# A change to a kernel

A Trainium2 kernel in raw Bass. Each change is traced through the code before it is run; then its result is given, and at the end why.

## The inputs

From the reference program:

~~~python
D_MODEL = 1024
BATCH = 1
SEQ = 256
DEPTH = 2
CHUNK = 64
PLE_DIM = 256
RMS_EPS = 1e-6
LRU_WIDTH = D_MODEL // 2
LRU_BLOCKS = 8
LRU_BLOCK = LRU_WIDTH // LRU_BLOCKS
CONV_WIDTH = 4
LRU_C = 8.0
ATT_HEADS = 8
ATT_HEAD_DIM = 64
ATT_WIDTH = ATT_HEADS * ATT_HEAD_DIM
IDX_HEADS = 8
IDX_DIM = 64
MAX_TOP_K = 256
Q_BLOCK = 128
N_BUCKETS = 32
MAX_DISTANCE = 128
EV_SPLIT = (LRU_WIDTH, LRU_WIDTH, ATT_WIDTH, ATT_WIDTH, ATT_WIDTH, IDX_HEADS * IDX_DIM, IDX_DIM, IDX_HEADS)
EV_IN = LRU_WIDTH * 2 + ATT_WIDTH * 3 + IDX_HEADS * IDX_DIM + IDX_DIM + IDX_HEADS
EV_OUT = LRU_WIDTH + ATT_WIDTH
RET_HEADS = 8
RET_QK_DIM = D_MODEL // RET_HEADS
RET_V_DIM = 2 * D_MODEL // RET_HEADS
RET_QK_WIDTH = RET_HEADS * RET_QK_DIM
RET_V_WIDTH = RET_HEADS * RET_V_DIM
OD_SPLIT = (RET_QK_WIDTH, RET_QK_WIDTH, RET_V_WIDTH, RET_V_WIDTH)
OD_IN = 2 * RET_QK_WIDTH + 2 * RET_V_WIDTH
ROPE_BASE = 10000.0
GN_EPS = 1e-5
N_GROUPS = 4
EXPERTS_PER_GROUP = 8
TOP_K_EXPERTS = 2
~~~

The reference program's inputs, by name, type and shape:

~~~text
x: float32 [1, 256, 1024]
p: float32 [2, 1, 256, 256]
rel_bias: float32 [32, 8]
mix_norm_g: float32 [2, 1024]
ffn_norm_g: float32 [2, 1024]
ple_norm_g: float32 [2, 1024]
ev_w_in: float32 [1, 1024, 3144]
ev_conv_w: float32 [1, 4, 512]
ev_conv_b: float32 [1, 512]
ev_lru_wa: float32 [1, 8, 64, 64]
ev_lru_ba: float32 [1, 512]
ev_lru_wx: float32 [1, 8, 64, 64]
ev_lru_bx: float32 [1, 512]
ev_lru_lambda: float32 [1, 512]
ev_q_norm_g: float32 [1, 64]
ev_k_norm_g: float32 [1, 64]
ev_w_out: float32 [1, 1024, 1024]
od_w_in: float32 [1, 1024, 6144]
od_gn_g: float32 [1, 2048]
od_w_out: float32 [1, 2048, 1024]
moe_w_group: float32 [2, 1024, 4]
moe_w_expert: float32 [2, 1024, 32]
moe_w_gate: float32 [2, 32, 1024, 512]
moe_w_up: float32 [2, 32, 1024, 512]
moe_w_down: float32 [2, 32, 512, 1024]
ple_w_up: float32 [2, 256, 1024]
ple_w_gate: float32 [2, 1024, 1024]
~~~

## The kernel

This version passes the check below. Parts that the changes do not touch are left out, as marked.

~~~python
from contextlib import ExitStack
import concourse.bass as bass
from concourse import mybir
ALU = mybir.AluOpType
ACT = mybir.ActivationFunctionType
F32 = mybir.dt.float32
I32 = mybir.dt.int32
AX = mybir.AxisListType.X
ds = bass.ds
P = 128
D = 1024
KD = D // P
S = 256
NT = S // P
BLK = 512
SLOT = KD * BLK
NSLOT = 6
NH = 8
HD = 64
CH = 64
TOPK = 64
NE = 32
NG = 4
EPG = NE // NG
FF = 512
KF = FF // P
PAIRS = 2 * S
NARROW = 64
WIDE = S
PADDED = PAIRS + WIDE
VD = 256
EPS = 1e-6
GN_EPS = 1e-5
GELU_C = 0.7978845608028654
BANKS = 8
VECS = 82
KEPT = 4 * P + PAIRS + 2 * NE + EPG + NH + VECS
REL0 = S - 1
MASK = -1.0e30
TAKEN = -3.0e38
OUTSIDE = -1.0e38
class Loads:
    def __init__(self):
        self.order = ["iq", "q", "xa", "k", "ga", "v", "out0", "out1"]
        self.moe = []
        self.expert_blocks(0)
        self.order += ["gate0_0", "gate0_1"]
        self.order += ["rq0", "rq1", "rk0", "rk1"] + [f"rv{c}" for c in range(4)] + [f"rg{c}" for c in range(4)]
        self.order += [f"rout{c}" for c in range(4)]
        self.expert_blocks(1)
        self.order += ["gate1_0", "gate1_1"]
    def expert_blocks(self, l):
        self.moe.append(len(self.order))
        self.order += ["expert", "expert", f"up{l}"] + ["expert"] * (3 * (NE - 1) + 1)
    def number(self, name):
        return self.order.index(name)
def pe_jobs():
    jobs = []
    xt = lambda w: [f"{w}_{c}" for c in range(4)]
    moe = lambda l: (xt(f"ffnT{l}") + [f"route{l}", f"up{l}_00", f"up{l}_01", f"count{l}", f"offset{l}",
                                       f"up{l}_10", f"up{l}_11"] + [f"sort{l}_{m}" for m in range(KD)]
                     + [f"wT{l}_{t}" for t in range(NT)])
    after = lambda l: ([f"comb{l}_{t}{n}" for t in range(2) for n in range(2)]
                       + xt(f"hT{l}") + [f"gate{l}_{t}{n}" for t in range(2) for n in range(2)])
    jobs += xt("mixT0") + ["iq0", "iq1", "ikw", "bias"]
    jobs += ["q0", "q1"] + [f"dots{t}_{c}" for t in range(NT) for c in range(4)] + ["qn0", "qn1", "xa0", "xa1"]
    jobs += ["k0", "k1", "kn0", "kn1", "ga0", "ga1"] + [f"lru{m}" for m in range(4)]
    jobs += ["v0"] + [f"logit{t}_{c}" for t in range(NT) for c in range(4)] + ["v1"]
    jobs += [f"out_{t}{n}" for t in range(2) for n in range(2)]
    jobs += ["probT00_0", "probT00_1", "probT10_0", "probT10_1", "probT11_0", "probT11_1", "pv0", "pv1"]
    jobs += moe(0) + after(0)
    jobs += xt("mixT1")
    for w in ("rq", "rk"):
        for c in range(2):
            jobs += [f"{w}{c}_{t}" for t in range(NT)]
            jobs += [f"{w}T{c}_{t}" for t in range(NT)]
    jobs += [f"rv{c}_{t}" for c in range(4) for t in range(NT)]
    for hd in range(NH + 1):
        jobs += [f"ret{hd}"] if hd < NH else []
        jobs += [f"ro{hd - 1}"] if hd else []
    for c in range(5):
        jobs += [f"rg{c}_{t}" for t in range(NT)] if c < 4 else []
        jobs += [f"yT{c - 1}_{t}" for t in range(NT)] if c else []
    jobs += [f"rout_{t}{n}" for t in range(2) for n in range(2)]
    jobs += moe(1) + after(1)
    return jobs
def banks_of(jobs):
    bank, turn, used = {}, {}, [0] * BANKS
    following = spare = 0
# ... lines 90 to 97 left out
        bank[name], turn[name] = b, used[b]
    return bank, turn
def trunk(nc, x, ple_norm_g, ev_w_in, ev_w_out, od_w_in, od_w_out, moe_w_gate, moe_w_up, moe_w_down, ple_w_up,
          ple_w_gate, l_kept, l_bias, l_index, l_lru, l_route, l_p, c_rope, c_decay, out):
    loads = Loads()
    JOBS = pe_jobs()
    assert len(set(JOBS)) == len(JOBS)
    BANK, TURN = banks_of(JOBS)
    bias_scratch = nc.dram_tensor("bias_scratch", (NH, BLK), F32).ap()
    y_sorted = nc.dram_tensor("y_sorted", (PADDED, D), F32).ap()
    bias_copies = nc.dram_tensor("bias_copies", (P, NH * BLK), F32).ap()
    with ExitStack() as ctx:
        def sb(name, shape, dt=F32):
            return ctx.enter_context(nc.sbuf_tensor(name, shape, dt))
        def sem(name):
            return ctx.enter_context(nc.semaphore(name))
# ... lines 114 to 118 left out
        arena = sb("arena", [P, 18720])
        kept = sb("kept", [P, KEPT])
        cmain = kept[:, 0:4 * P + PAIRS]
        ident, before, ones, headmean = (cmain[:, i * P:(i + 1) * P] for i in range(4))
# ... lines 123 to 126 left out
        neghalf = small[:, 2 * NE + EPG:2 * NE + EPG + NH]
# ... lines 128 to 131 left out
        ggn = vecs[:, 32:48]
# ... lines 133 to 147 left out
        ps = ctx.enter_context(nc.psum_tensor("ps", [P, BANKS, 512], F32))
        def view(off, *dims, base=arena):
            n = 1
            for d in dims:
                n *= d
            assert base is not arena or off + n <= 18720, off + n
            v = base[:, off:off + n]
            names = "abcd"[:len(dims)]
            if len(dims) == 1:
                return v
            return v.rearrange(f"p ({' '.join(names)}) -> p {' '.join(names)}", **dict(zip(names, dims)))
        xT2 = xT[:, :, :].rearrange("p k s -> p (k s)")
        def slot(n, k, cols):
            return ring[:, n % NSLOT, :].rearrange("p (k n) -> p k n", k=k, n=cols) if k * cols == SLOT \
                else ring[:, n % NSLOT, 0:k * cols].rearrange("p (k n) -> p k n", k=k)
        R = 0
        xc, thr, thg, aa, tz, gsq = (view(R + 1024 * i, 4, S) for i in range(6))
# ... lines 165 to 181 left out
        lruw = view(o, 2, 4, P); o += 1024
        v_t = view(0, NT, 512, base=xn)
        iqT = view(1024, 4, S, base=xn)
        ybT = view(0, 4, S, base=xT2)
        o = 0
        rkT = view(o, 2, NH, S); o += 4096
        yT = view(0, 2 * KD, S)
        rotd = view(o, 2, 512); o += 1024
        rv = view(o, NT, NH * VD); o += 4096
        ro = view(o, NT, NH * VD); o += 4096
        decay = view(o, NH, S); o += 2048
        rope = view(o, NT, 2, P); o += 512
        inner = view(o, 3, 384); o += 1152
# ... lines 195 to 228 left out
        bank_read = sem("bank_read")
        lamexp_ready, lamabs_ready = sem("lamexp_ready"), sem("lamabs_ready")
        pads_zero = sem("pads_zero")
        conv_ready = sem("conv_ready")
        z_ready, az_ready = sem("z_ready"), sem("az_ready")
        gelu_in, gelu_tanh = sem("gelu_in"), sem("gelu_tanh")
        usq_ready, uroot_ready, uinv_ready = sem("usq_ready"), sem("uroot_ready"), sem("uinv_ready")
        ya_ready = sem("ya_ready")
        max_ready, exp_ready, probs_ready = sem("max_ready"), sem("exp_ready"), sem("probs_ready")
        h_ready = sem("h_ready")
        rlog_ready, rexp_ready = sem("rlog_ready"), sem("rexp_ready")
        assign_ready = sem("assign_ready")
        info_ready, sorter_ready, pos_ready, wm_ready = (sem("info_ready"), sem("sorter_ready"), sem("pos_ready"),
# ... lines 242 to 248 left out
        rot_parts, rot_ready = sem("rot_parts"), sem("rot_ready")
        inner_ready = sem("inner_ready")
        gn_ready, gn_root = sem("gn_ready"), sem("gn_root")
        gtanh_ready, gtanh_used, ret_y_ready = sem("gtanh_ready"), sem("gtanh_used"), sem("ret_y_ready")
        ro_ready = sem("ro_ready")
        def bank(name):
            return ps[:, BANK[name], :]
        def full(eng, name):
            eng.wait_ge(bank_full[BANK[name]], TURN[name])
        def emptied(name, ins):
            ins.then_inc(bank_free[BANK[name]], 1)
        def taken(eng, name):
            eng.wait_ge(bank_free[BANK[name]], TURN[name])
        class Steps:
            def __init__(self, eng, sem):
                self.eng, self.sem, self.n = eng, sem, 0
            def __call__(self, ins):
                self.n += 1
                ins.then_inc(self.sem, 1)
            def sync(self):
                self.eng.wait_ge(self.sem, self.n)
        def bc(ap, axis, shape):
            return ap.unsqueeze(axis).to_broadcast(shape)
        even = ev_w_in[0].rearrange("(k p) n -> p k n", p=P)
        oddw = od_w_in[0].rearrange("(k p) n -> p k n", p=P)
        COL = {"xa": 0, "ga": 512, "q": 1024, "k": 1536, "v": 2048, "iq": 2560}
        IK = 3072
# ... lines 276 to 278 left out
        RELEASE = {"iq": "iq1", "q": "q1", "xa": "xa1", "k": "k1", "ga": "ga1", "v": "v1", "out0": "out_11",
# ... lines 280 to 287 left out
        def _(sync):
# ... lines 289 to 317 left out
            def plain(n):
                slot_free(n)
                dst, src = source(loads.order[n])
                k, cols = dst.shape[1], dst.shape[2]
                sync.dma_start(slot(n, k, cols), src).then_inc(landed[n % NSLOT], 16)
            def expert(l, n, kind, e):
                w = (eg, eu, ed)[kind][l]
                dst = slot(n, KD, BLK) if kind < 2 else slot(n, KF, D)
                sync.dma_start(dst.unsqueeze(1), w[:, ds(e, 1), :, :]).then_inc(landed[n % NSLOT], 16)
# ... lines 327 to 376 left out
        def _(pe):
            next_job = [0]
            def begin(name):
                j = next_job[0]
                assert JOBS[j] == name, (JOBS[j], name)
                next_job[0] += 1
                if TURN[name] > 1:
                    pe.wait_ge(bank_free[BANK[name]], TURN[name] - 1)
                return bank(name)
            def end(name, ins):
                ins.then_inc(bank_full[BANK[name]], 1)
            def arrived(name):
                n = loads.number(name)
                pe.wait_ge(landed[n % NSLOT], 16 * (n // NSLOT + 1))
                return n
            def transposes(name, sources, base=0):
                b = begin(name)
                for i, src in enumerate(sources):
                    ins = nc.tensor.transpose(b[:, i * P:(i + 1) * P], src, ident)
                end(name, ins)
            def features(names, w, rhs):
                for half, name in enumerate(names):
                    b = begin(name)
                    for i in range(2):
                        m = 2 * half + i
                        for k in range(KD):
                            ins = nc.tensor.matmul(b[:, i * S:(i + 1) * S], w[:, k, m * P:(m + 1) * P], rhs[:, k, :],
                                                   start=k == 0, stop=k == KD - 1)
                    end(name, ins)
            def tokens(names, w, first=0):
                for t, name in enumerate(names, first):
                    b = begin(name)
                    for k in range(KD):
                        ins = nc.tensor.matmul(b, xT[:, k, t * P:(t + 1) * P], w[:, k, :], start=k == 0,
                                               stop=k == KD - 1)
                    end(name, ins)
            def rows(name, lhs, blocks, kper, tiles=range(NT)):
                part = held_rows(name, tiles, kper)
                for i, blk in enumerate(blocks):
                    part(lhs, blk, i * kper, kper * len(blocks))
# ... lines 417 to 432 left out
            def norm_transposes(name, count, src):
                for c in range(4):
                    if c == 0:
                        pe.wait_ge(*count)
                    transposes(f"{name}_{c}", [src[:, t, k * P:(k + 1) * P] for k in (2 * c, 2 * c + 1)
                                               for t in range(NT)])
# ... lines 439 to 469 left out
            def head_means(names, srcs):
                for i, (name, src) in enumerate(zip(names, srcs)):
                    b = begin(name)
                    taken(pe, src)
                    end(name, nc.tensor.matmul(b, headmean, sq[:, i, :], start=True, stop=True))
# ... lines 475 to 523 left out
            def moe(l):
# ... lines 525 to 535 left out
                def embed(t):
                    rows(f"up{l}", lambda k, t: pT[:, l, k, t * P:(t + 1) * P], [f"up{l}"], 2, (t,))
                embed(0)
                pe.wait_ge(assign_ready, l + 1)
                A = assign[:, 2].rearrange("p t g e -> p t (g e)")
# ... lines 541 to 595 left out
                    def chunks(width, nc_):
                        for c in range(nc_):
                            for k in range(KF):
                                ins = nc.tensor.transpose(ps[:, 4 + c, k * width:(k + 1) * width],
                                                          hid[0:width, c, k * P:(k + 1) * P],
                                                          ident[0:width, 0:width])
                        ins.then_inc(turned_full, 1)
# ... lines 603 to 626 left out
                def step(s, n, it, parity):
                    gate_up(n, it, s, parity)
                    turn(s - 1)
                    down_of(n + 2, it, s - 1)
# ... lines 631 to 651 left out
                for c in range(4):
                    taken(pe, f"hT{l}_{c}")
                rows(f"gate{l}", lambda k, t: xT[:, k, t * P:(t + 1) * P], [f"gate{l}_0", f"gate{l}_1"], 4)
            moe(0)
            norm_transposes("mixT1", (xn_ready, NT * 3), xn_t)
            for c in range(4):
                taken(pe, f"mixT1_{c}")
            for i, w in enumerate(("rq", "rk")):
                for c in range(2):
                    tokens([f"{w}{c}_{t}" for t in range(NT)], slot(arrived(f"{w}{c}"), KD, BLK))
                    for t in range(NT):
                        n = 4 * i + 2 * c + t
                        pe.wait_ge(rot_ready, n + 1)
                        transposes(f"{w}T{c}_{t}", [rotd[:, n % 2, j * P:(j + 1) * P] for j in range(4)])
            for c in range(4):
                tokens([f"rv{c}_{t}" for t in range(NT)], slot(arrived(f"rv{c}"), KD, BLK))
            for w in ("rq", "rk"):
                for c in range(2):
                    for t in range(NT):
                        taken(pe, f"{w}T{c}_{t}")
            for c in range(4):
                for t in range(NT):
                    taken(pe, f"rv{c}_{t}")
            for hd in range(NH + 1):
                if hd < NH:
                    b = begin(f"ret{hd}")
                    nc.tensor.matmul(b[:, 0:S], rkT[:, 1, hd, 0:P], rkT[:, 0, hd, :], start=True, stop=True)
                    end(f"ret{hd}", nc.tensor.matmul(b[:, S:S + P], rkT[:, 1, hd, P:S], rkT[:, 0, hd, P:S],
                                                     start=True, stop=True))
                if hd:
                    g = hd - 1
                    b = begin(f"ro{g}")
                    pe.wait_ge(inner_ready, g + 1)
                    e = slice(g * VD, (g + 1) * VD)
                    nc.tensor.matmul(b[:, 0:VD], inner[:, g % 3, 0:P], rv[:, 0, e], start=True, stop=True)
                    nc.tensor.matmul(b[:, VD:2 * VD], inner[:, g % 3, P:S], rv[:, 0, e], start=True, stop=False)
                    end(f"ro{g}", nc.tensor.matmul(b[:, VD:2 * VD], inner[:, g % 3, S:S + P], rv[:, 1, e],
                                                   start=False, stop=True))
            for c in range(5):
                if c < 4:
                    tokens([f"rg{c}_{t}" for t in range(NT)], slot(arrived(f"rg{c}"), KD, BLK))
                if c:
                    for t in range(NT):
                        pe.wait_ge(ret_y_ready, 2 * (c - 1) + t + 1)
                        transposes(f"yT{c - 1}_{t}", [ro[:, t, (4 * (c - 1) + j) * P:(4 * (c - 1) + j + 1) * P]
                                                     for j in range(4)])
            for c in range(4):
                for t in range(NT):
                    taken(pe, f"yT{c}_{t}")
            rows("rout", lambda k, t: yT[:, k, t * P:(t + 1) * P], [f"rout{c}" for c in range(4)], 4)
            moe(1)
            assert next_job[0] == len(JOBS)
        @block.scalar
        def _(act):
            a = Steps(act, act_step)
            sc = nc.scalar
            def load(dst, src, s):
                act.dma_start(dst, src).then_inc(s, 16)
# ... lines 710 to 712 left out
            def norm(i, ready):
                for t in range(NT):
                    act.wait_ge(*ready(t))
                    sc.activation(xn[:, t * D:(t + 1) * D], h[:, t, :], ACT.Square,
                                  accum_out=nrm[:, t:t + 1]).then_inc(sumsq_ready, 1)
            def copy_out(name, dst, src, scale=1.0):
                full(act, name)
                emptied(name, sc.activation(dst, src, ACT.Copy, scale=scale))
            def gained(name, g, c):
                full(act, name)
                for i in range(2):
                    ins = sc.activation(xT[:, 2 * c + i, :], bank(name)[:, i * S:(i + 1) * S], ACT.Identity,
                                        scale=g[:, 2 * c + i:2 * c + i + 1])
                emptied(name, ins)
# ... lines 727 to 733 left out
            act.wait_ge(lamabs_ready, 1)
            sc.activation(sp[:, 1, :], sp[:, 0, :], ACT.Exp, scale=-1.0).then_inc(lamexp_ready, 1)
            for i in range(2):
                copy_out(f"iq{i}", iqT[:, 2 * i:2 * i + 2, :].rearrange("p m s -> p (m s)"), bank(f"iq{i}"))
# ... lines 738 to 742 left out
            def raw_and_square(name, which, i):
                full(act, name)
                a(sc.activation(qkT[:, which, 2 * i:2 * i + 2, :].rearrange("p m s -> p (m s)"), bank(name), ACT.Copy))
                emptied(name, sc.activation(sq[:, i, :], bank(name), ACT.Square))
# ... lines 747 to 757 left out
            def roots(first):
                for i in range(2):
                    act.wait_ge(qms_ready, first + i + 1)
                    sc.activation(rsq[:, i, :], rsq[:, i, :], ACT.Sqrt).then_inc(qstd_ready, 1)
            roots(0)
            act.wait_ge(pads_zero, 1)
# ... lines 764 to 781 left out
            act.wait_ge(gelu_in, 1)
            sc.activation(gsq, gsq, ACT.Tanh, scale=GELU_C).then_inc(gelu_tanh, 1)
            act.wait_ge(bias_stored, 16)
            act.wait_ge(z_ready, 1)
            a(sc.activation(aa, thr, ACT.Exp, scale=-1.0))
            sc.activation(tz, thr, ACT.Tanh).then_inc(az_ready, 1)
            act.wait_ge(usq_ready, 1)
            sc.activation(tz, tz, ACT.Sqrt, scale=2.0).then_inc(uroot_ready, 1)
            copy_out("v0", v_t[:, 0, :], bank("v0"))
            for t in range(NT):
                act.wait_ge(max_ready, t + 1)
                for hd in range(NH):
                    sc.activation(lgt[t][:, hd, :], lgt[t][:, hd, :], ACT.Exp, bias=soft[:, 0, t, hd:hd + 1],
                                  accum_out=soft[:, 1, t, hd:hd + 1]).then_inc(exp_ready, 1)
            copy_out("v1", v_t[:, 1, :], bank("v1"))
# ... lines 797 to 803 left out
            def moe(l):
# ... lines 805 to 807 left out
                act.wait_ge(rlog_ready, 2 * l + 1)
                sc.activation(r8[:, 0, :, 0:NG], r8[:, 0, :, 0:NG], ACT.Exp).then_inc(rexp_ready, 1)
                for t in range(NT):
                    if t == 1:
                        act.wait_ge(rlog_ready, 2 * l + 2)
                        sc.activation(r1[:, 5, :], r1[:, 5, :], ACT.Exp).then_inc(rexp_ready, 1)
                    for half in range(2):
                        name = f"up{l}_{t}{half}"
# ... lines 816 to 828 left out
                def gate_tanh(e):
                    count = act.value_load(counts[0:1, ds(e, 1)], min_val=0, max_val=S)
                    def chunks(dst, src):
                        if not (isinstance(e, int) and e == 0):
                            act.wait_ge(hid_ready, NE * l + e)
                        act.wait_ge(gate_full, NE * l + 1 + e)
                        sc.activation(dst, src, ACT.Tanh, scale=0.5).then_inc(tanh_done, 1)
                    with act.If(count > NARROW):
                        chunks(th, ps[:, 0:2, :])
                    with act.Else():
                        chunks(th[0:NARROW, 0, :], ps[0:NARROW, 0, :])
# ... lines 840 to 842 left out
                    def before():
                        if not (isinstance(e, int) and e == 0):
                            act.wait_ge(y_stored, 32 * NE * l + e * 32)
                        act.wait_ge(y_full, NE * l + 1 + e)
# ... lines 847 to 896 left out
            norm(2, lambda t: (h_ready, NT * 2 + t + 1))
            act.wait_ge(h_ready, NT * 3)
            act.dma_start(decay, c_decay).then_inc(odd_loaded, 16)
            act.dma_start(rope, c_rope).then_inc(odd_loaded, 16)
            for c in (1, 3):
                gained(f"mixT1_{c}", gmix[:, 1, :], c)
            for i, w in enumerate(("rq", "rk")):
                for c in range(2):
                    for t in range(NT):
                        copy_out(f"{w}T{c}_{t}", rkT[:, i, 4 * c:4 * c + 4, t * P:(t + 1) * P],
                                 bank(f"{w}T{c}_{t}").rearrange("p (h s) -> p h s", h=4))
            for c in range(4):
                for t in range(NT):
                    copy_out(f"rv{c}_{t}", rv[:, t, c * 512:(c + 1) * 512], bank(f"rv{c}_{t}"))
            for n in range(8):
                if n >= 2:
                    act.wait_ge(gtanh_used, n - 1)
                name = f"rg{n // 2}_{n % 2}"
                full(act, name)
                sc.activation(rota[:, n % 2, 0, :], bank(name), ACT.Tanh, scale=0.5).then_inc(gtanh_ready, 1)
            moe(1)
        @block.vector
        def _(dve):
            v = Steps(dve, dve_step)
            ve = nc.vector
            def normalise(i):
                dve.wait_ge(sumsq_ready, NT * (i + 1))
                ve.tensor_scalar(nrm[:, 2:4], nrm[:, 0:2], 1.0 / D, EPS, ALU.mult, ALU.add).then_inc(ms_ready, 1)
                dve.wait_ge(rstd_ready, i + 1 + i // 2)
                for t in range(NT):
                    ve.tensor_scalar(xn[:, t * D:(t + 1) * D], h[:, t, :], nrm[:, 2 + t:3 + t], None,
                                     ALU.mult).then_inc(xn_ready, 1)
            def gained(name, g, c):
                full(dve, name)
                for i in range(2):
                    ins = ve.tensor_scalar(xT[:, 2 * c + i, :], bank(name)[:, i * S:(i + 1) * S],
                                           g[:, 2 * c + i:2 * c + i + 1], None, ALU.mult)
                    if i == 0:
                        v(ins)
                emptied(name, ins)
            def add_rows(name, i):
                for t in range(NT):
                    for half in range(2):
                        job = f"{name}_{t}{half}"
                        hh = h[:, t, half * 512:(half + 1) * 512]
                        full(dve, job)
                        emptied(job, ve.tensor_tensor(hh, hh, bank(job), ALU.add))
                        taken(dve, job)
                    dve.sem_inc(h_ready, 1)
# ... lines 946 to 1052 left out
                    ins.then_inc(z_ready, 1)
            dve.wait_ge(conv_ready, 4)
            v(ve.scalar_tensor_tensor(out=thg, in0=thg, scalar=1.0, in1=xc, op0=ALU.add, op1=ALU.mult))
            dve.wait_ge(gelu_tanh, 1)
            v(ve.scalar_tensor_tensor(out=gaT, in0=gsq, scalar=1.0, in1=gaT, op0=ALU.add, op1=ALU.mult))
            dve.wait_ge(az_ready, 1)
            ve.tensor_scalar(thr, tz, 1.0, None, ALU.add).then_inc(usq_ready, 1)
            dve.wait_ge(uroot_ready, 1)
            v(ve.scalar_tensor_tensor(out=thg, in0=tz, scalar=0.5, in1=thg, op0=ALU.mult, op1=ALU.mult))
            v.sync()
            dve.wait_ge(uinv_ready, 1)
            v(ve.tensor_tensor(thg, thg, thr, ALU.mult))
            v.sync()
            for m in range(4):
                v(ve.tensor_tensor_scan(xc[:, m, :], aa[:, m, :], thg[:, m, :], 0.0, ALU.mult, ALU.add))
            v.sync()
            for m in range(4):
                ve.scalar_tensor_tensor(out=gaT[:, m, :], in0=xc[:, m, :], scalar=0.5, in1=gaT[:, m, :],
                                        op0=ALU.mult, op1=ALU.mult).then_inc(ya_ready, 1)
            dve.wait_ge(ya_ready, 4)
            for t in range(NT):
# ... lines 1074 to 1087 left out
                v.sync()
                ve.tensor_scalar(soft[:, 0, t, :], soft[:, 0, t, :], -1.0, None, ALU.mult).then_inc(max_ready, 1)
            for t in range(NT):
                keys = (t + 1) * P
# ... lines 1092 to 1097 left out
            def first_of(n_src, n_key, n_dst, best, width, scratch):
                src, key, dst = n_src, r8[:, n_key, :, 0:width], r8[:, n_dst, :, 0:width]
                v(ve.tensor_tensor(key, src, bc(best, 2, [P, NT, width]), ALU.is_equal))
                v.sync()
                v(ve.tensor_tensor(key, key, bc(falling[:, 0:width], 1, [P, NT, width]), ALU.mult))
                v.sync()
                v(ve.tensor_reduce(scratch, key, AX, ALU.max))
                v.sync()
                v(ve.tensor_tensor(dst, key, bc(scratch, 2, [P, NT, width]), ALU.is_equal))
                v.sync()
            def moe(l):
# ... lines 1109 to 1145 left out
                A = [assign[:, i].rearrange("p t g e -> p t (g e)") for i in range(3)]
# ... lines 1147 to 1202 left out
                def fetch(e, parity):
                    start = dve.value_load(firsts[0:1, ds(e, 1)], min_val=0, max_val=PAIRS)
                    n = dve.value_load(counts[0:1, ds(e, 1)], min_val=0, max_val=S)
                    with dve.If(n > NARROW):
                        ve.tensor_copy(window[parity], xsT[:, :, ds(start, WIDE)]).then_inc(window_ready, 1)
                    with dve.Else():
                        ve.tensor_copy(window[parity][:, :, 0:NARROW],
                                       xsT[:, :, ds(start, NARROW)]).then_inc(window_ready, 1)
                def count_of(e):
                    return dve.value_load(counts[0:1, ds(e, 1)], min_val=0, max_val=S)
                def gated(e):
                    with dve.If(count_of(e) > NARROW):
                        dve.wait_ge(tanh_done, NE * l + 1 + e)
                        ve.scalar_tensor_tensor(out=th, in0=th, scalar=1.0, in1=ps[:, 0:2, :], op0=ALU.add,
                                                op1=ALU.mult).then_inc(gated_done, 1)
                    with dve.Else():
                        dve.wait_ge(tanh_done, NE * l + 1 + e)
                        t0 = th[0:NARROW, 0, :]
                        ve.scalar_tensor_tensor(out=t0, in0=t0, scalar=1.0, in1=ps[0:NARROW, 0, :], op0=ALU.add,
                                                op1=ALU.mult).then_inc(gated_done, 1)
                def hidden(e):
                    with dve.If(count_of(e) > NARROW):
                        dve.wait_ge(gated_done, NE * l + 1 + e)
                        dve.wait_ge(up_full, NE * l + 1 + e)
                        ve.scalar_tensor_tensor(out=hid, in0=th, scalar=0.5, in1=ps[:, 2:4, :], op0=ALU.mult,
                                                op1=ALU.mult).then_inc(hid_ready, 1)
                    with dve.Else():
                        dve.wait_ge(gated_done, NE * l + 1 + e)
                        dve.wait_ge(up_full, NE * l + 1 + e)
                        ve.scalar_tensor_tensor(out=hid[0:NARROW, 0, :], in0=th[0:NARROW, 0, :], scalar=0.5,
                                                in1=ps[NARROW:P, 2, :], op0=ALU.mult,
                                                op1=ALU.mult).then_inc(hid_ready, 1)
                def turned(e):
                    with dve.If(count_of(e) > NARROW):
                        dve.wait_ge(turned_full, NE * l + 1 + e)
                        ve.tensor_copy(hidT.rearrange("p k (c n) -> p c k n", c=2),
                                       ps[:, 4:6, :].rearrange("p c (k n) -> p c k n", k=KF)).then_inc(turned_taken, 1)
                    with dve.Else():
                        dve.wait_ge(turned_full, NE * l + 1 + e)
                        ve.tensor_copy(hidT[:, :, 0:NARROW], ps[:, 4, 0:KF * NARROW].rearrange(
                            "p (k n) -> p k n", k=KF)).then_inc(turned_taken, 1)
                def step(s, parity):
                    gated(s)
                    turned(s - 1)
                    hidden(s)
                    fetch(s + 1, 1 - parity)
# ... lines 1249 to 1284 left out
            for i, w in enumerate(("rq", "rk")):
                for c in range(2):
                    for t in range(NT):
# ... lines 1288 to 1290 left out
                        if n >= 2:
                            dve.wait_ge(rot_ready, n - 1)
                        src = bank(name).rearrange("p (h a d) -> p h a d", h=4, a=2)
                        pa, pb = (rota[:, n % 2, j, :].rearrange("p (h a d) -> p h a d", h=4, a=2) for j in range(2))
                        cs, sn = (rope[:, t, j, :] for j in range(2))
                        v(ve.tensor_tensor(rota[:, n % 2, 0, :].rearrange("p (h d) -> p h d", h=4),
                                           bank(name).rearrange("p (h d) -> p h d", h=4), bc(cs, 1, [P, 4, P]),
                                           ALU.mult))
                        v(ve.tensor_tensor(pb[:, :, 0, :], src[:, :, 1, :], bc(sn[:, 0:64], 1, [P, 4, 64]), ALU.mult))
                        emptied(name, ve.tensor_tensor(pb[:, :, 1, :], src[:, :, 0, :],
                                                       bc(sn[:, 64:128], 1, [P, 4, 64]), ALU.mult))
                        taken(dve, name)
                        dve.sem_inc(rot_parts, 1)
            for hd in range(NH + 1):
                if hd < NH:
                    name = f"ret{hd}"
                    full(dve, name)
                    if hd >= 3:
                        full(dve, f"ro{hd - 3}")
                    v(ve.tensor_tensor(inner[:, hd % 3, 0:S], bank(name)[:, 0:S], decay[:, hd, :], ALU.mult))
                    emptied(name, ve.tensor_tensor(inner[:, hd % 3, S:S + P], bank(name)[:, S:S + P],
                                                   decay[:, hd, 0:P], ALU.mult))
                    taken(dve, name)
                    dve.sem_inc(inner_ready, 1)
                if hd:
                    g = hd - 1
                    name = f"ro{g}"
                    full(dve, name)
                    for t in range(NT):
                        v(ve.bn_stats(out=rt[:, 8 * t:8 * t + 6], in_=bank(name)[:, t * VD:(t + 1) * VD]))
                    v.sync()
# ... lines 1322 to 1327 left out
                    for t in range(NT):
                        ins = ve.tensor_scalar(ro[:, t, g * VD:(g + 1) * VD], bank(name)[:, t * VD:(t + 1) * VD],
                                               rt[:, 16 + 2 * t:17 + 2 * t], rt[:, 24 + t:25 + t], ALU.subtract,
                                               ALU.mult)
                        if t == 0:
                            v(ins)
                    emptied(name, ins)
            for g in range(NH):
                taken(dve, f"ro{g}")
            def odd_back(c, t):
                name = f"yT{c}_{t}"
                full(dve, name)
                emptied(name, ve.tensor_tensor(yT[:, 4 * c:4 * c + 4, t * P:(t + 1) * P],
                                               bank(name).rearrange("p (k s) -> p k s", k=4),
                                               bc(ggn[:, 4 * c:4 * c + 4], 2, [P, 4, P]), ALU.mult))
            for n in range(10):
                if n < 8:
                    c, t = divmod(n, 2)
                    name = f"rg{c}_{t}"
                    dve.wait_ge(gtanh_ready, n + 1)
                    emptied(name, ve.scalar_tensor_tensor(out=rota[:, n % 2, 1, :], in0=rota[:, n % 2, 0, :],
                                                          scalar=1.0, in1=bank(name), op0=ALU.add, op1=ALU.mult))
                    taken(dve, name)
                    dve.sem_inc(gtanh_used, 1)
                    cols = ro[:, t, c * 512:(c + 1) * 512]
                    ve.tensor_tensor(cols, cols, rota[:, n % 2, 1, :], ALU.mult).then_inc(ret_y_ready, 1)
                if n >= 2:
                    odd_back((n - 2) // 2, n % 2)
            add_rows("rout", 0)
            moe(1)
        @block.gpsimd
        def _(pool):
            g = Steps(pool, pool_step)
            po = nc.gpsimd
# ... lines 1362 to 1365 left out
            ins.then_inc(pads_zero, 1)
            pool.wait_ge(const_loaded, 16)
            def root(i):
                pool.wait_ge(ms_ready, i + 1)
                po.tensor_tensor(nrm[:, 2:4], nrm[:, 2:4], neghalf[:, 0:2], ALU.pow).then_inc(rstd_ready, 1)
            root(0)
            for t in range(NT):
                keys = (t + 1) * P
                pool.wait_ge(bias_loaded, 32)
                pool.wait_ge(mask_ready, t + 1)
                po.tensor_tensor(bias[t], bias[t], bc(score[:, t, 0:keys], 1, [P, NH, keys]),
                                 ALU.add).then_inc(bias_masked, 1)
            pool.wait_ge(usq_ready, 1)
            po.tensor_tensor(thr, thr, bc(neghalf[:, 0:4], 2, [P, 4, S]), ALU.pow).then_inc(uinv_ready, 1)
            def moe(l):
                root(3 * l + 1)
                pool.wait_ge(h_ready, NT * (3 * l + 1))
                po.memset(xsT[:, :, PAIRS:PADDED], 0.0).then_inc(last_zeroed, 1)
                pool.dma_start(pleg, ple_norm_g[l:l + 1, :].to_broadcast([P, D])).then_inc(pleg_loaded, 16)
                pool.wait_ge(pos_ready, l + 1)
                pool.wait_ge(sorter_ready, l + 1)
                for t in range(NT):
                    g(po.tensor_scalar(Wm[:, t, :], iota, pos[:, 0, t:t + 1], wgt[:, 0, t:t + 1], ALU.is_equal,
                                       ALU.mult))
                    g(po.tensor_scalar(w2[:, t, :], iota, pos[:, 1, t:t + 1], wgt[:, 1, t:t + 1], ALU.is_equal, ALU.mult))
                g.sync()
                for t in range(NT):
                    g(po.tensor_tensor(Wm[:, t, :], Wm[:, t, :], w2[:, t, :], ALU.add))
                g.sync()
                pool.sem_inc(wm_ready, 1)
                root(3 * l + 2)
            moe(0)
            root(3)
            for n in range(8):
                pool.wait_ge(rot_parts, n + 1)
                if n >= 2:
                    i, c, t = (n - 2) // 4, (n - 2) // 2 % 2, n % 2
                    full(pool, f"{('rq', 'rk')[i]}T{c}_{t}")
                po.tensor_tensor(rotd[:, n % 2, :], rota[:, n % 2, 0, :], rota[:, n % 2, 1, :],
                                 ALU.add).then_inc(rot_ready, 1)
            for hd in range(NH):
                pool.wait_ge(gn_ready, hd + 1)
                po.tensor_tensor(rt[:, 24:26], rt[:, 24:26], neghalf[:, 0:2], ALU.pow).then_inc(gn_root, 1)
            moe(1)
_INS = ["x", "ple_norm_g", "ev_w_in", "ev_w_out", "od_w_in", "od_w_out", "moe_w_gate", "moe_w_up", "moe_w_down",
# ... lines 1411 to 1449 left out
    rows = [g[n].reshape(-1, P) for n in ("mix_norm_g", "ffn_norm_g", "od_gn_g", "ev_conv_w", "ev_conv_b", "ev_lru_ba",
                                          "ev_lru_bx", "ev_lru_lambda")]
# ... lines 1452 to 1466 left out
def kernel(**inputs):
    import concourse.bacc as _bacc
    from concourse.bass_utils import run_bass_kernel_spmd as _run
    nc = _bacc.Bacc("TRN2", target_bir_lowering=False, num_devices=1)
    arrays, args = {}, []
    for name, a in _laid_out(inputs).items():
        arrays[f"in_{name}_dram"] = a
        args.append(nc.dram_tensor(f"in_{name}_dram", a.shape, mybir.dt.from_np(a.dtype), kind="ExternalInput").ap())
    args.append(nc.dram_tensor("out_dram", (1, S, D), F32, kind="ExternalOutput").ap())
    trunk(nc, *args)
    r = _run(nc, [arrays], core_ids=[0])
    return r.results[0]["out_dram"]
~~~

## The check

Each version is built for the chip and then run in the instruction-level simulator with its race detector on. The run must end, and the outputs must be finite and agree with the reference within bounds. A version can fail by a data race, a semaphore race, a deadlock, NaN or inf, wrong values, a read of memory that it has not written, or a refusal by the build. The simulator fills memory that was never written with NaN and refuses most reads of bytes that still belong to an earlier tile.

## Change 1, to the kernel above

~~~diff
--- before.py
+++ after.py
@@ -54,6 +54,9 @@
         self.order += ["expert", "expert", f"up{l}"] + ["expert"] * (3 * (NE - 1) + 1)
     def number(self, name):
         return self.order.index(name)
+ROTATED = ("rq0", "rq1", "rk0", "rk1")
+GATE_LAG, BACK_LAG = 2, 4
+HEAD_STEPS = NH + BACK_LAG
 def pe_jobs():
     jobs = []
     xt = lambda w: [f"{w}_{c}" for c in range(4)]
@@ -70,17 +73,18 @@
     jobs += ["probT00_0", "probT00_1", "probT10_0", "probT10_1", "probT11_0", "probT11_1", "pv0", "pv1"]
     jobs += moe(0) + after(0)
     jobs += xt("mixT1")
-    for w in ("rq", "rk"):
-        for c in range(2):
-            jobs += [f"{w}{c}_{t}" for t in range(NT)]
-            jobs += [f"{w}T{c}_{t}" for t in range(NT)]
-    jobs += [f"rv{c}_{t}" for c in range(4) for t in range(NT)]
-    for hd in range(NH + 1):
-        jobs += [f"ret{hd}"] if hd < NH else []
-        jobs += [f"ro{hd - 1}"] if hd else []
-    for c in range(5):
-        jobs += [f"rg{c}_{t}" for t in range(NT)] if c < 4 else []
-        jobs += [f"yT{c - 1}_{t}" for t in range(NT)] if c else []
+    for i, w in enumerate(ROTATED):
+        jobs += [f"{w}_{t}" for t in range(NT)]
+        jobs += [f"{ROTATED[i - 1]}T_{t}" for t in range(NT)] if i else []
+    jobs += [f"rv0_{t}" for t in range(NT)] + [f"rk1T_{t}" for t in range(NT)]
+    jobs += [f"rv{c}_{t}" for c in range(1, 4) for t in range(NT)]
+    for i in range(HEAD_STEPS):
+        jobs += [f"ret{i}"] if i < NH else []
+        jobs += [f"ro{i - 1}"] if 0 < i <= NH else []
+        n = i - GATE_LAG
+        jobs += [f"rg{n // 2}_{n % 2}"] if 0 <= n < NH else []
+        n = i - BACK_LAG
+        jobs += [f"yT{n // 2}_{n % 2}"] if 0 <= n < NH else []
     jobs += [f"rout_{t}{n}" for t in range(2) for n in range(2)]
     jobs += moe(1) + after(1)
     return jobs
@@ -185,7 +189,7 @@
         ybT = view(0, 4, S, base=xT2)
         o = 0
         rkT = view(o, 2, NH, S); o += 4096
-        yT = view(0, 2 * KD, S)
+        yT = [view(2048 * (c % 2) + 1024 * (c // 2), 4, S) for c in range(4)]
         rotd = view(o, 2, 512); o += 1024
         rv = view(o, NT, NH * VD); o += 4096
         ro = view(o, NT, NH * VD); o += 4096
@@ -232,7 +236,7 @@
         conv_ready = sem("conv_ready")
         z_ready, az_ready = sem("z_ready"), sem("az_ready")
         gelu_in, gelu_tanh = sem("gelu_in"), sem("gelu_tanh")
-        usq_ready, uroot_ready, uinv_ready = sem("usq_ready"), sem("uroot_ready"), sem("uinv_ready")
+        usq_ready, uroot_ready = sem("usq_ready"), sem("uroot_ready")
         ya_ready = sem("ya_ready")
         max_ready, exp_ready, probs_ready = sem("max_ready"), sem("exp_ready"), sem("probs_ready")
         h_ready = sem("h_ready")
@@ -656,29 +660,32 @@
             norm_transposes("mixT1", (xn_ready, NT * 3), xn_t)
             for c in range(4):
                 taken(pe, f"mixT1_{c}")
-            for i, w in enumerate(("rq", "rk")):
-                for c in range(2):
-                    tokens([f"{w}{c}_{t}" for t in range(NT)], slot(arrived(f"{w}{c}"), KD, BLK))
-                    for t in range(NT):
-                        n = 4 * i + 2 * c + t
-                        pe.wait_ge(rot_ready, n + 1)
-                        transposes(f"{w}T{c}_{t}", [rotd[:, n % 2, j * P:(j + 1) * P] for j in range(4)])
+            def turn_rotated(i):
+                for t in range(NT):
+                    n = 2 * i + t
+                    pe.wait_ge(rot_ready, n + 1)
+                    transposes(f"{ROTATED[i]}T_{t}", [rotd[:, n % 2, j * P:(j + 1) * P] for j in range(4)])
+            for i, w in enumerate(ROTATED):
+                tokens([f"{w}_{t}" for t in range(NT)], slot(arrived(w), KD, BLK))
+                if i:
+                    turn_rotated(i - 1)
+            tokens([f"rv0_{t}" for t in range(NT)], slot(arrived("rv0"), KD, BLK))
+            turn_rotated(3)
+            for c in range(1, 4):
+                tokens([f"rv{c}_{t}" for t in range(NT)], slot(arrived(f"rv{c}"), KD, BLK))
+            for w in ROTATED:
+                for t in range(NT):
+                    taken(pe, f"{w}T_{t}")
             for c in range(4):
-                tokens([f"rv{c}_{t}" for t in range(NT)], slot(arrived(f"rv{c}"), KD, BLK))
-            for w in ("rq", "rk"):
-                for c in range(2):
-                    for t in range(NT):
-                        taken(pe, f"{w}T{c}_{t}")
-            for c in range(4):
                 for t in range(NT):
                     taken(pe, f"rv{c}_{t}")
-            for hd in range(NH + 1):
+            for hd in range(HEAD_STEPS):
                 if hd < NH:
                     b = begin(f"ret{hd}")
                     nc.tensor.matmul(b[:, 0:S], rkT[:, 1, hd, 0:P], rkT[:, 0, hd, :], start=True, stop=True)
                     end(f"ret{hd}", nc.tensor.matmul(b[:, S:S + P], rkT[:, 1, hd, P:S], rkT[:, 0, hd, P:S],
                                                      start=True, stop=True))
-                if hd:
+                if 0 < hd <= NH:
                     g = hd - 1
                     b = begin(f"ro{g}")
                     pe.wait_ge(inner_ready, g + 1)
@@ -687,18 +694,17 @@
                     nc.tensor.matmul(b[:, VD:2 * VD], inner[:, g % 3, P:S], rv[:, 0, e], start=True, stop=False)
                     end(f"ro{g}", nc.tensor.matmul(b[:, VD:2 * VD], inner[:, g % 3, S:S + P], rv[:, 1, e],
                                                    start=False, stop=True))
-            for c in range(5):
-                if c < 4:
-                    tokens([f"rg{c}_{t}" for t in range(NT)], slot(arrived(f"rg{c}"), KD, BLK))
-                if c:
-                    for t in range(NT):
-                        pe.wait_ge(ret_y_ready, 2 * (c - 1) + t + 1)
-                        transposes(f"yT{c - 1}_{t}", [ro[:, t, (4 * (c - 1) + j) * P:(4 * (c - 1) + j + 1) * P]
-                                                     for j in range(4)])
+                if 0 <= hd - GATE_LAG < NH:
+                    c, t = divmod(hd - GATE_LAG, 2)
+                    tokens([f"rg{c}_{t}"], slot(arrived(f"rg{c}"), KD, BLK), t)
+                if 0 <= hd - BACK_LAG < NH:
+                    c, t = divmod(hd - BACK_LAG, 2)
+                    pe.wait_ge(ret_y_ready, 2 * c + t + 1)
+                    transposes(f"yT{c}_{t}", [ro[:, t, (4 * c + j) * P:(4 * c + j + 1) * P] for j in range(4)])
             for c in range(4):
                 for t in range(NT):
                     taken(pe, f"yT{c}_{t}")
-            rows("rout", lambda k, t: yT[:, k, t * P:(t + 1) * P], [f"rout{c}" for c in range(4)], 4)
+            rows("rout", lambda k, t: yT[k // 4][:, k % 4, t * P:(t + 1) * P], [f"rout{c}" for c in range(4)], 4)
             moe(1)
             assert next_job[0] == len(JOBS)
         @block.scalar
@@ -786,7 +792,7 @@
             a(sc.activation(aa, thr, ACT.Exp, scale=-1.0))
             sc.activation(tz, thr, ACT.Tanh).then_inc(az_ready, 1)
             act.wait_ge(usq_ready, 1)
-            sc.activation(tz, tz, ACT.Sqrt, scale=2.0).then_inc(uroot_ready, 1)
+            sc.activation(tz, tz, ACT.Sqrt).then_inc(uroot_ready, 1)
             copy_out("v0", v_t[:, 0, :], bank("v0"))
             for t in range(NT):
                 act.wait_ge(max_ready, t + 1)
@@ -900,14 +906,19 @@
             act.dma_start(rope, c_rope).then_inc(odd_loaded, 16)
             for c in (1, 3):
                 gained(f"mixT1_{c}", gmix[:, 1, :], c)
-            for i, w in enumerate(("rq", "rk")):
-                for c in range(2):
-                    for t in range(NT):
-                        copy_out(f"{w}T{c}_{t}", rkT[:, i, 4 * c:4 * c + 4, t * P:(t + 1) * P],
-                                 bank(f"{w}T{c}_{t}").rearrange("p (h s) -> p h s", h=4))
+            def turned_out(j):
+                i, c = divmod(j, 2)
+                for t in range(NT):
+                    name = f"{ROTATED[j]}T_{t}"
+                    copy_out(name, rkT[:, i, 4 * c:4 * c + 4, t * P:(t + 1) * P],
+                             bank(name).rearrange("p (h s) -> p h s", h=4))
+            for j in range(3):
+                turned_out(j)
             for c in range(4):
                 for t in range(NT):
                     copy_out(f"rv{c}_{t}", rv[:, t, c * 512:(c + 1) * 512], bank(f"rv{c}_{t}"))
+                if c == 0:
+                    turned_out(3)
             for n in range(8):
                 if n >= 2:
                     act.wait_ge(gtanh_used, n - 1)
@@ -1056,12 +1067,11 @@
             dve.wait_ge(gelu_tanh, 1)
             v(ve.scalar_tensor_tensor(out=gaT, in0=gsq, scalar=1.0, in1=gaT, op0=ALU.add, op1=ALU.mult))
             dve.wait_ge(az_ready, 1)
-            ve.tensor_scalar(thr, tz, 1.0, None, ALU.add).then_inc(usq_ready, 1)
+            v(ve.tensor_tensor(thr, aa, aa, ALU.mult))
+            v.sync()
+            ve.scalar_tensor_tensor(out=tz, in0=thr, scalar=1.0, in1=tz, op0=ALU.add, op1=ALU.mult).then_inc(usq_ready, 1)
             dve.wait_ge(uroot_ready, 1)
             v(ve.scalar_tensor_tensor(out=thg, in0=tz, scalar=0.5, in1=thg, op0=ALU.mult, op1=ALU.mult))
-            v.sync()
-            dve.wait_ge(uinv_ready, 1)
-            v(ve.tensor_tensor(thg, thg, thr, ALU.mult))
             v.sync()
             for m in range(4):
                 v(ve.tensor_tensor_scan(xc[:, m, :], aa[:, m, :], thg[:, m, :], 0.0, ALU.mult, ALU.add))
@@ -1301,7 +1311,13 @@
                                                        bc(sn[:, 64:128], 1, [P, 4, 64]), ALU.mult))
                         taken(dve, name)
                         dve.sem_inc(rot_parts, 1)
-            for hd in range(NH + 1):
+            def odd_back(c, t):
+                name = f"yT{c}_{t}"
+                full(dve, name)
+                emptied(name, ve.tensor_tensor(yT[c][:, :, t * P:(t + 1) * P],
+                                               bank(name).rearrange("p (k s) -> p k s", k=4),
+                                               bc(ggn[:, 4 * c:4 * c + 4], 2, [P, 4, P]), ALU.mult))
+            for hd in range(HEAD_STEPS):
                 if hd < NH:
                     name = f"ret{hd}"
                     full(dve, name)
@@ -1312,7 +1328,7 @@
                                                    decay[:, hd, 0:P], ALU.mult))
                     taken(dve, name)
                     dve.sem_inc(inner_ready, 1)
-                if hd:
+                if 0 < hd <= NH:
                     g = hd - 1
                     name = f"ro{g}"
                     full(dve, name)
@@ -1332,16 +1348,8 @@
                         if t == 0:
                             v(ins)
                     emptied(name, ins)
-            for g in range(NH):
-                taken(dve, f"ro{g}")
-            def odd_back(c, t):
-                name = f"yT{c}_{t}"
-                full(dve, name)
-                emptied(name, ve.tensor_tensor(yT[:, 4 * c:4 * c + 4, t * P:(t + 1) * P],
-                                               bank(name).rearrange("p (k s) -> p k s", k=4),
-                                               bc(ggn[:, 4 * c:4 * c + 4], 2, [P, 4, P]), ALU.mult))
-            for n in range(10):
-                if n < 8:
+                n = hd - GATE_LAG
+                if 0 <= n < NH:
                     c, t = divmod(n, 2)
                     name = f"rg{c}_{t}"
                     dve.wait_ge(gtanh_ready, n + 1)
@@ -1349,10 +1357,13 @@
                                                           scalar=1.0, in1=bank(name), op0=ALU.add, op1=ALU.mult))
                     taken(dve, name)
                     dve.sem_inc(gtanh_used, 1)
+                    for g in (2 * c, 2 * c + 1):
+                        taken(dve, f"ro{g}")
                     cols = ro[:, t, c * 512:(c + 1) * 512]
                     ve.tensor_tensor(cols, cols, rota[:, n % 2, 1, :], ALU.mult).then_inc(ret_y_ready, 1)
-                if n >= 2:
-                    odd_back((n - 2) // 2, n % 2)
+                n = hd - BACK_LAG
+                if 0 <= n < NH:
+                    odd_back(n // 2, n % 2)
             add_rows("rout", 0)
             moe(1)
         @block.gpsimd
@@ -1375,8 +1386,6 @@
                 pool.wait_ge(mask_ready, t + 1)
                 po.tensor_tensor(bias[t], bias[t], bc(score[:, t, 0:keys], 1, [P, NH, keys]),
                                  ALU.add).then_inc(bias_masked, 1)
-            pool.wait_ge(usq_ready, 1)
-            po.tensor_tensor(thr, thr, bc(neghalf[:, 0:4], 2, [P, 4, S]), ALU.pow).then_inc(uinv_ready, 1)
             def moe(l):
                 root(3 * l + 1)
                 pool.wait_ge(h_ready, NT * (3 * l + 1))
@@ -1399,8 +1408,8 @@
             for n in range(8):
                 pool.wait_ge(rot_parts, n + 1)
                 if n >= 2:
-                    i, c, t = (n - 2) // 4, (n - 2) // 2 % 2, n % 2
-                    full(pool, f"{('rq', 'rk')[i]}T{c}_{t}")
+                    t = n % 2
+                    full(pool, f"{ROTATED[(n - 2) // 2]}T_{t}")
                 po.tensor_tensor(rotd[:, n % 2, :], rota[:, n % 2, 0, :], rota[:, n % 2, 1, :],
                                  ALU.add).then_inc(rot_ready, 1)
             for hd in range(NH):
~~~

### Trace

1. The diff, hunk by hunk.
   - New constants: `ROTATED`, `GATE_LAG = 2`, `BACK_LAG = 4`, `HEAD_STEPS = 12`.
   - `pe_jobs`: rotated transposes trail by one token pair and are renamed `rq0T_0` and so on. The `ret`, `ro`, `rg` and `yT` jobs interleave in 12 steps.
   - `yT` becomes four views at offsets 0, 2048, 1024 and 3072.
   - Semaphore `uinv_ready` is removed.
   - PE: `turn_rotated`, the merged head loop, and `rows("rout")` indexing the list.
   - ACT: Sqrt loses `scale=2.0`; `turned_out` is added.
   - DVE: LRU algebra on `thr`, `aa`, `tz`; `odd_back` moves up; gates and back copies join the head loop.
   - Pool: the LRU `pow` is removed; the `full` names change.

2. Job order against `begin`'s assert. PE emits rq0, rq1, rq0T, rk0, rq1T, rk1, rk0T, then rv0, rk1T, rv1 to rv3. The list gives the same. In the merged loop, step 0 is ret0 and step 1 is ret1, ro0. Step 4 is ret4, ro3, rg1_0, yT0_0; step 8 is ro7, rg3_0, yT2_0. Step 9 is rg3_1, yT2_1; step 11 is yT3_1. `tokens([f"rg{c}_{t}"], ..., t)` enumerates from `first=t`, so token tile t is used. Both sides agree.

3. Rotation ring with the extra lag: can it deadlock? DVE n=4 waits `rot_ready >= 3`. Pool n=2 gives that after `full` of `ROTATED[0]T_0`. PE reaches rq0T_0 after the rq1 tokens, needing only `rot_ready >= 1`. Middle: rq1T_1 is n=3 and needs `rot_ready >= 4`, where Pool n=3 waits for rq0T_1, already issued. Last: rk1T_1 is n=7 and needs 8, where Pool n=7 waits for `ROTATED[2]T_1` = rk0T_1, issued after rk1 and before rv0. No cycle among these waits.

4. Are `rotd` and `rota` overwritten early? `rotd[:, n % 2, :]` at n=2 is written after rq0T_0 filled its bank, so PE has read it. For n=6, `(6-2)//2 = 2`, t=0, giving rk0T_0, which is transpose job 4. `rota` at n waits `rot_ready >= n-1`, so the Pool read of n-2 is over. Both rings are guarded.

5. ACT copy order. It takes rq0T, rq1T, rk0T, rv0_0, rv0_1, rk1T, then rv1 onward, as PE produces them. `divmod(3, 2)` gives i=1, c=1, so rk1 lands in `rkT[:, 1, 4:8]`. PE takes all eight T jobs and all eight rv jobs before ret0, so `rkT` and `rv` are complete.

6. Does `yT` overwrite live `rkT`? `rkT[:, 0, hd]` starts at 256*hd and `rkT[:, 1, hd]` at 2048+256*hd. yT[0] is 0..1023, q heads 0 to 3; first written at step 4 after `full` of yT0_0, which PE issues after ret4. yT[1] is 2048..3071, k heads 0 to 3, written from step 6. yT[2] is 1024..2047, q heads 4 to 7, written at step 8, after ret7 of step 7. yT[3] is 3072..4095, from step 10. Matmuls complete in program order by the Trainium skill's TensorE page, so each bank-full count covers the earlier reads. The old layout would have put chunk 1 over q heads 4 to 7 at step 6; the permutation avoids that.

7. Does the gate multiply read finished `ro` columns? At hd=2, n=0, c=0: `ro1` was normalised earlier in the same step, and `taken` for ro0 and ro1 precedes the multiply. Columns 0..511 are heads 0 and 1. At hd=8, n=6, c=3: heads 6 and 7, with ro7 just emptied. The t=0 write of each head only increments `dve_step`, but the later t=1 write on the same strict-FIFO engine carries the counted increment. The removed loop over all `taken` is replaced pairwise.

8. Head loop progress. PE step i waits `inner_ready >= i`, from the first part of DVE step i-1. It waits `ret_y_ready >= i-3`, from DVE step i-2. DVE step i needs ret_i, ro_{i-1}, rg of i-2 and yT of i-4, all PE step i. ACT's tanh n waits `gtanh_used >= n-1`, released in DVE step n. For n=7: 6, given at step 7, before DVE's step-9 use. `banks_of` is partly omitted. If banks were reused in a ring of eight, a full step of four jobs would need only work from two steps back, which closes; the actual assignment is not printed.

9. `rota` now lives alongside `inner`, `decay` and `rt`. This layer's printed arena views end at 17024, and a 2048-element `rota` would not fit in the remaining 1696, so it has another base; that base and `rt`'s place are omitted. The rotation's Pool reads are over before rg0_0, since PE waited `rot_ready` 8 before that job. For gates, slot n%2 of tanh is rewritten after `gtanh_used >= n-1`, hence after use n-2. For gates the second plane is written and read only by DVE, with `taken(dve, name)` before the multiply; the next gate's `taken(dve, name)` covers that multiply before the plane is rewritten. Nothing printed shows an overlap.

10. Weight slots. `arrived("rg0")` is called twice with the same threshold `16 * (n // NSLOT + 1)`. Could the slot be refilled between the two tiles? The `RELEASE` entries for rg are omitted. Token job names and load order are unchanged, and no renamed T job consumes weights. No printed line breaks this.

11. LRU algebra. With z in `thr`, `aa = exp(-z)` and `tz = tanh(z)`. Old factor: sqrt(2 tz) times (1+tz)^-0.5, the square root of 2 tanh z/(1+tanh z) = 1-exp(-2z). New: `thr = aa*aa`, then `(thr+1)*tz` = (1+exp(-2z)) tanh z = 1-exp(-2z). Sqrt without a scale matches. The later multiply by `thr` is rightly gone, and 0.5 stays. For small z the product avoids cancellation.

12. LRU ordering. Is `aa` written before DVE reads it? Exp only increments `act_step`, but the following Tanh carries `az_ready`, and ScalarE is strict FIFO; Tanh's completion also covers both ACT reads of `thr`. `v(...)`, `v.sync()` separate the square from its reader. `usq_ready` orders the in-place `tz` before Sqrt, and `uroot_ready` orders Sqrt before the multiply. The product into `thg` is followed by `v.sync()` before the scans. Both tensor inputs start at partition 0 and have shape [P, 4, S]. `aa` survives for the scan.

13. Lost order through Pool. `uinv_ready` also told DVE that Pool's bias additions had ended. `bias_masked` still signals these; its waiters are in omitted lines. Pool's next writes follow `ms_ready`, `h_ready` and `pos_ready`. The printed LRU writes after the removed wait go to `thg`, `xc` and `gaT`, and DVE already wrote those before the wait, so it never protected them.

14. `rout`. k runs 0 to 15; `yT[k // 4][:, k % 4, ...]` gives chunk and row as `odd_back` wrote them, `4 * c + j`. PE takes all eight yT jobs first. In the DVE loop, `g` is rebound at the gate and set again at the next ro step, so no index leaks.

15. Weighing. No fault follows from the printed lines. The riskiest new access is `odd_back` writing `yT[c]` over `rkT` while heads still run; it is closed by `full(dve, name)` with PE order and the permuted offsets. Remaining doubt lies in omitted bank assignment, `RELEASE` and buffer placement. The forecast is a pass.

Verdict before the run: it passes the check (chance of passing: 86 in 100).

### Result

The version passed the check.

## Why change 1 passed

A near version failed with a data race:

~~~text
RaceCondition: Single-core race (core 0)
WRITE(arena) without proper synchronization with prior op READ(arena) which is PE instruction #1624, but this WRITE is only synchronized with PE instructions through #1623.
Prior Instruction I-1804 :  PE Matmult wait:S[bank_free0]>=18 out=[dt.float32@ps_set:[[4096, 128], [1, 256]]] in=[dt.float32@arena_set+1792:[[18720, 128], [1, 256]], dt.float32@arena_set+3840:[[18720, 128], [1, 128]]] start_tensor_calc=True stop_tensor_calc=True tile_size=(128, 128) tile_position=(0, 0) 
[cut]
~~~

From that version to this one:

~~~diff
--- before.py
+++ after.py
@@ -190,5 +190,5 @@
         o = 0
         rkT = view(o, 2, NH, S); o += 4096
-        yT = view(0, 2 * KD, S)
+        yT = [view(2048 * (c % 2) + 1024 * (c // 2), 4, S) for c in range(4)]
         rotd = view(o, 2, 512); o += 1024
         rv = view(o, NT, NH * VD); o += 4096
@@ -705,5 +705,5 @@
                 for t in range(NT):
                     taken(pe, f"yT{c}_{t}")
-            rows("rout", lambda k, t: yT[:, k, t * P:(t + 1) * P], [f"rout{c}" for c in range(4)], 4)
+            rows("rout", lambda k, t: yT[k // 4][:, k % 4, t * P:(t + 1) * P], [f"rout{c}" for c in range(4)], 4)
             moe(1)
             assert next_job[0] == len(JOBS)
@@ -1315,5 +1315,5 @@
                 name = f"yT{c}_{t}"
                 full(dve, name)
-                emptied(name, ve.tensor_tensor(yT[:, 4 * c:4 * c + 4, t * P:(t + 1) * P],
+                emptied(name, ve.tensor_tensor(yT[c][:, :, t * P:(t + 1) * P],
                                                bank(name).rearrange("p (k s) -> p k s", k=4),
                                                bc(ggn[:, 4 * c:4 * c + 4], 2, [P, 4, P]), ALU.mult))
~~~

The easiest place to break was the gain copy writing `yT` over `rkT` while heads still run. The line that keeps it right is `yT = [view(2048 * (c % 2) + 1024 * (c // 2), 4, S) for c in range(4)]`. It puts chunk 1 at 2048..3071, the k heads 0 to 3, first written at step 6. Chunk 2 goes over q heads 4 to 7 at step 8, after `ret7` of step 7.

The near version had `yT = view(0, 2 * KD, S)`, so chunk 1 lay at 1024..2047. The message's reader takes arena+1792 (256 columns) and arena+3840 (128 columns). These are q head 7 and k head 7, the first matmul of `ret7`.

The message does not name the writer. It is likely `odd_back(1, 0)` at step 6, whose last row covers 1792..1919. Its `full(dve, name)` waits for `yT1_0`, the last PE job before `ret7`. That fits a write ordered through #1623 against a read at #1624.

The rule comes from code and message: a bank-full wait covers PE work up to that job, not the next. That earlier matmuls are covered too comes from the Trainium skill's TensorE page, by which matmuls complete in program order.

The trace in hindsight. The forecast was right. Step 6 decided it: it placed all four chunks, and said the contiguous layout would put "chunk 1 over q heads 4 to 7 at step 6", which the near version's message bears out.

Step 13 goes beyond the printed code: it says DVE "already wrote those before the wait", but the printed lines show that for `thg` and `gaT` only; `xc` is only read there.

Steps 8, 9 and 10 rested on left-out bank assignment, the placement of `rota` and `rt`, and `RELEASE`; step 13 also on unseen `bias_masked` waiters. The pass settles these doubts for the checker; a run on the chip is not run.

To carry over. When a later stage is interleaved with the loop it used to follow and its output aliases that loop's input, list for each step which columns are written and which later step still reads them. A wait on a PE job orders the write after PE reads issued up to that job, not after later ones.
